# A change to a kernel

A Trainium2 kernel in raw Bass. Each change is traced through the code before it is run; then its result is given, and at the end why.

## The inputs

From the reference program:

~~~python
D_MODEL = 1024
BATCH = 1
SEQ = 512
DEPTH = 2
N_MEM = 256
NORM_EPS = 1e-6
A_HEAD_DIM = 64
A_WIDTH = D_MODEL // 2
A_HEADS = A_WIDTH // A_HEAD_DIM
A_DECAY_LORA = 64
A_ICLR_LORA = 64
A_GATE_LORA = 128
A_COLS = 3 * A_WIDTH + A_DECAY_LORA + A_ICLR_LORA + A_GATE_LORA
A_GN_EPS = 64e-5
B_HEAD_DIM = 64
B_WIDTH = D_MODEL // 2
B_HEADS = B_WIDTH // B_HEAD_DIM
B_COLS = 4 * B_WIDTH
RET_CHUNK = 128
ROPE_BASE = 10000.0
HYB_COLS = A_COLS + B_COLS
C_HEAD_DIM = 64
C_V_DIM = 2 * C_HEAD_DIM
C_HEADS = D_MODEL // C_V_DIM
Q_BLOCK = 128
REL_BUCKETS = 32
REL_MAX_DIST = 128
X_HEADS = 4
X_HEAD_DIM = D_MODEL // X_HEADS
D_FF = 4 * D_MODEL
N_EVEN = (DEPTH + 1) // 2
N_ODD = DEPTH // 2
MEM_LEN = 256
EPS = 1e-6
NEG_INF = -1e30
FORCE_SCORE = 1e4
POOL_WIDTH = D_MODEL // 2
POOL_WINDOWS = (2, 4, 8, 16)
POOL_GROUPS = len(POOL_WINDOWS)
POOL_GROUP_DIM = POOL_WIDTH // POOL_GROUPS
DN_WIDTH = D_MODEL - POOL_WIDTH
DN_HEAD_DIM = 128
DN_HEADS = DN_WIDTH // DN_HEAD_DIM
def setup_inputs(seed=0):
    out = dict(first_inputs(seed))
    for name, value in second_inputs(seed + 1).items():
        if name != "x":
            out[name + "_2"] = value
    return out
def setup_inputs(seed=0):
    import zlib
    import numpy as np
    out = dict(_drawn_inputs(seed))
    spreads = {}
    factors = {'mem_norm_w': 8.0,
     'norm_cross_w': 8.0,
     'rwkv_w2': 5.689,
     'rwkv_ln_w': 6.351,
     'rwkv_ln_b': 4.937,
     'ret_ln_w': 5.169,
     'diff_lq1': 5.17,
     'diff_lq2': 8.0,
     'diff_ln_w': 6.114,
     'a_o_norm_2': 3.269,
     'c_ln_2': 3.265,
     'c_pe_k_2': 8.0,
     'c_pe_v_2': 2.906,
     'xa_ln_2': 8.0,
     'xa_mem_ln_2': 6.455}
    for name, (base, spread) in spreads.items():
        noise = np.random.default_rng([zlib.crc32(name.encode()), seed]).standard_normal(out[name].shape)
        drawn = base * np.exp(spread * noise) if base else spread * noise
        out[name] = jnp.asarray(drawn.astype(out[name].dtype))
    for name, factor in factors.items():
        out[name] = (out[name] * factor).astype(out[name].dtype)
    return out
~~~

## The kernel

This version passes the check below. Parts that the changes do not touch are left out, as marked.

~~~python
from contextlib import ExitStack, contextmanager
from functools import partial
import math
import numpy as np
import concourse.bass as bass
from concourse import mybir
F32 = mybir.dt.float32
F32R = mybir.dt.float32r
ACT = mybir.ActivationFunctionType
ALU = mybir.AluOpType
AX = mybir.AxisListType
P = 128
D = 1024
T = 512
M = 256
KD = D // P
NT = T // P
NM = M // P
# ... lines 19 to 84 left out
    out, at = {}, 0
# ... lines 86 to 89 left out
def constants():
# ... lines 91 to 93 left out
    row, col = (i % CH)[:, None], np.arange(CH)[None, :]
# ... lines 95 to 142 left out
class Signal:
    def __init__(self, sem):
        self.sem, self.total, self.base = sem, 0, 0
# ... lines 146 to 148 left out
    def at(self, n):
        return self.base + n
class Core:
    def __init__(self, nc, ctx, dram):
        self.nc, self.ctx, self.dram = nc, ctx, dram
        self.signals, self.uses = {}, {}
# ... lines 155 to 157 left out
        sb = lambda name, shape, dt=F32: ctx.enter_context(nc.sbuf_tensor(name, shape, dt))
# ... lines 159 to 170 left out
        self.before = self.tri[:, 0, :]
# ... lines 172 to 174 left out
        self.landed = [self.counter(f"weights_landed{s}") for s in range(RAW)]
        self.hi_made = self.counter("weights_hi_made")
        self.lo_made = self.counter("weights_lo_made")
# ... lines 178 to 183 stand in the diff
        return self.signals[name]
    def v(self, name, col=0):
        at = self.vec_at[name][0] + col
        return self.vec[:, at:at + 1]
    @contextmanager
    def memory(self, side="left"):
        with ExitStack() as ctx:
            def sb(name, shape, dt=F32):
                self.uses[name] = self.uses.get(name, 0) + 1
                name = name if self.uses[name] == 1 else f"{name}_{self.uses[name]}"
                return ctx.enter_context(self.nc.sbuf_tensor(name, shape, dt, side=side))
            yield sb
    def begin(self, name):
        s = self.counter(name)
        s.base = s.total
        return s
# ... lines 200 to 207 stand in the diff
    def load_block(self, sp, b, source=None, width=None, at=None):
        if b >= RAW:
            sp.wait_ge(self.lo_made.sem, (b if at is None else at) - RAW + 1)
# ... lines 211 to 235 left out
class Tables:
    def __init__(self, c, signal, *loads):
        self.c, self.loads = c, loads
        self.landed = c.begin(signal)
    def issue(self, sp):
        for dst, name in self.loads:
# ... lines 242 to 248 stand in the diff
        w = width // KD
        n = w // P if form == "T" else n_tok // P
        shapes.append((form, w, tile, n))
        tile += n
    first_tile = c.tile_done.total
# ... lines 254 to 259 left out
    elif side:
        side.start()
        n = (len(blocks) - 2) // 2
        parts = [range(KD * i // n, KD * (i + 1) // n) for i in range(n)]
# ... lines 264 to 270 left out
    with c.stage("linear_tile_taken", "linear_tile_scaled") as (block, taken, scaled):
# ... lines 272 to 291 left out
        def _(pe):
            for i, ((b, _, _), (form, w, t0, n)) in enumerate(zip(blocks, shapes)):
# ... lines 294 to 296 left out
                for j in range(n):
                    t = t0 + j
                    if t >= 4:
                        pe.wait_ge(taken.sem, taken.at(t - 3))
                    if form == "T":
                        out = c.ps[:, t % 4, 0:n_tok]
                        pairs = [(whi[:, k, P * j:P * j + P], x_hi[:, k, :], wlo[:, k, P * j:P * j + P], x_lo[:, k, :])
                                 for k in range(KD)]
                    else:
                        out = c.ps[:, t % 4, 0:w]
# ... lines 307 to 313 stand in the diff
                            norm.parts.wait_lo(pe, n_m // 3)
                        mm = pe.matmul(out, a, x, start=n_m == 0, stop=n_m == len(products) - 1)
# ... lines 316 to 330 left out
        def work(eng, split, evac, side_steps, late_steps, scale, beside_step):
            for i, (form, w, t0, n) in enumerate(shapes):
# ... lines 333 to 341 left out
                for t in range(t0, t0 + n):
                    if late and scale:
                        scale(eng, t, t - t0, form, w)
                    if evac:
                        if late:
                            eng.wait_ge(scaled.sem, scaled.at(t + 1))
                        else:
                            eng.wait_ge(c.tile_done.sem, first_tile + t + 1)
                        evac(eng, t, c.ps[:, t % 4, :], taken)
                if i in side_steps and not side.plan:
                    side_steps[i](eng)
                if beside_step:
# ... lines 354 to 359 stand in the diff
            work(dve, c.make_lo, dve_evac, dve_side, late and (norm.late_sums, lambda dve: None), scale, beside and beside.dve)
class InverseRoots:
    def __init__(self, c, sums, dim, eps, col):
        self.c, self.sums, self.dim, self.eps = c, sums, dim, eps
        self.var, self.std, self.r, self.half, self.rstd = (col[:, i, :] for i in range(5))
        self.summed, self.var_ready, self.root_ready, self.step, self.ready = \
            (c.begin(n) for n in ("sum_ready", "var_ready", "root_ready", "root_step", "rstd_ready"))
# ... lines 367 to 378 left out
class TokenRoots:
    def __init__(self, c, name, sums, dim, eps, col, turn=0):
        self.c, self.sums, self.dim, self.eps, self.turn = c, sums, dim, eps, turn
        self.var, self.std, self.r, self.half, self.rstd = col
        open_signal = c.counter if turn else c.begin
        self.var_ready, self.root_ready, self.step = (open_signal(f"{name}_{part}") for part in ("var_ready", "root_ready", "root_step"))
# ... lines 385 to 396 left out
class Parts:
    def __init__(self, c, src, weight, hi, lo, name="x"):
        self.c, self.src, self.weight, self.hi, self.lo = c, src, weight, hi, lo
        self.hi_ready, self.lo_ready = c.begin(f"{name}_hi_ready"), c.begin(f"{name}_lo_ready")
# ... lines 401 to 403 left out
    def lo_part(self, dve, k):
        hi = self.hi[:, k, :].bitcast(F32)
# ... lines 406 to 415 left out
class Ahead(Parts):
    EARLY = KD - 1
    def __init__(self, c, weight, pair=None, place=None):
        if place is None:
            self.scope = c.memory("right")
            sb = self.scope.__enter__()
            self.room = sb("a_x_hi", [P, KD, T], F32R), sb("a_x_lo", [P, KD, T], F32R), sb("a_both", [P, KD])
        else:
            self.scope, self.room = place.scope, place.room
        hi, lo, self.both = self.room
        self.pair = pair
        super().__init__(c, c.hT, (lambda k: self.both[:, k:k + 1]) if pair else weight, hi, lo, "next_x" if place else "x")
        self.both_ready = c.begin("faded")
    def close(self):
        self.scope.__exit__(None, None, None)
# ... lines 431 to 436 left out
class Squares:
    def __init__(self, c):
        self.c, self.scope = c, c.memory("right")
        self.room = self.scope.__enter__()("a_square", [P, 3, T])
        self.total = self.room[:, 0, :]
        self.made, self.added = c.begin("square_ready"), c.begin("square_added")
    def close(self):
        self.scope.__exit__(None, None, None)
    def place(self, k):
        return self.room[:, 1 + (k - 1) % 2 if k else 0, :]
    def square(self, act, k):
        if k >= 3:
            act.wait_ge(self.added.sem, self.added.at(k - 2))
        act.activation(self.place(k), self.c.hT[:, k, :], ACT.Square).then_inc(self.made.sem, self.made.up())
    def add(self, dve, k):
        dve.wait_ge(self.made.sem, self.made.at(k + 1))
        self.c.link(dve, dve.tensor_tensor(self.total, self.total, self.place(k), ALU.add), self.added)
class Added:
    def __init__(self, c, ahead):
        self.c, self.ahead = c, ahead
    def evac(self, dve, t, psum, done):
# ... lines 458 to 469 left out
    def act(self, act, i):
        added = self.tiles_taken
        for t in (2 * i, 2 * i + 1):
            if t < Ahead.EARLY:
                act.wait_ge(added.sem, added.at(t + 1))
                self.ahead.hi_part(act, t)
                self.ahead.squares.square(act, t)
class Norm:
    POOL, plan = 3, None
# ... lines 479 to 485 stand in the diff
        self.landed, self.square, self.added, self.spread, self.normed, self.hi_ready, self.lo_pool, self.lo_dve = \
            (c.begin(n) for n in ("source_landed", "square_ready", "square_added", "rstd_spread", "norm_ready", "norm_hi_ready",
# ... lines 488 to 494 left out
    def squares(self, tiles, act):
        if self.source is not None and tiles[0] == 0:
            act.wait_ge(self.landed.sem, self.landed.at(16))
        for k in tiles:
            act.activation(self.buf[:, k, 0:self.n_tok], self.src[:, k, :], ACT.Square).then_inc(self.square.sem, self.square.up())
# ... lines 500 to 504 left out
    def sums(self, pe, added=KD - 1):
        pe.wait_ge(self.added.sem, self.added.at(added))
# ... lines 507 to 514 left out
    def lo_part(self, eng, k, done):
        eng.wait_ge(self.hi_ready.sem, self.hi_ready.at(k + 1))
        eng.tensor_tensor(self.lo[:, k, :], self.buf[:, k, 0:self.n_tok], self.hi[:, k, :].bitcast(F32), ALU.subtract).then_inc(done.sem, done.up())
# ... lines 518 to 528 left out
    def hi_parts(self, tiles, act):
        for k in tiles:
            act.wait_ge(self.normed.sem, self.normed.at(k + 1))
            act.activation(self.hi[:, k, :], self.buf[:, k, 0:self.n_tok], ACT.Copy).then_inc(self.hi_ready.sem, self.hi_ready.up())
# ... lines 533 to 538 left out
    def late_row(self, act):
        act.wait_ge(self.spread.sem, self.spread.at(1))
        act.activation(self.row, self.c.ps[:, 5, 0:self.n_tok], ACT.Copy).then_inc(self.row_ready.sem, self.row_ready.up())
# ... lines 542 to 544 left out
    def late_products(self, pe, t):
        if t == 1:
            pe.wait_ge(self.c.tables.sem, 48)
# ... lines 548 to 550 left out
    def emit(self, block, first=None):
# ... lines 552 to 558 left out
    def emit_first(self, block, first):
# ... lines 560 to 567 left out
        def _(dve):
            c.make_lo(dve, first[0], first[2])
            dve.wait_ge(c.source.sem, 32)
            for k in range(KD):
                self.parts.lo_part(dve, k)
            self.opening(dve)
    def emit_parts(self, block, first):
# ... lines 575 to 580 stand in the diff
        def _(dve):
            for k in range(done, KD):
                self.parts.lo_part(dve, k)
    def emit_whole(self, block):
# ... lines 585 to 602 left out
        if self.hi is not None:
            @block.gpsimd
            def _(pool):
                self.lo_parts(pool)
# ... lines 607 to 613 stand in the diff
        dve.tensor_tensor(self.buf[:, 0, :], self.buf[:, 0, :], self.buf[:, 1, :], ALU.add).then_inc(self.added.sem, self.added.up())
    def late_products(self, pe, t):
        if t == 0:
# ... lines 617 to 619 left out
class FinalNorm:
    def __init__(self, c, norm, weight, sum_taken, taken, out):
        self.c, self.norm, self.weight, self.taken, self.out = c, norm, weight, taken, out
        self.sum_taken = lambda k: sum_taken.at(taken + k + 1)
        self.residual = sum_taken
        self.squared, self.added, self.summed, self.spread, self.applied, self.stored = \
            (c.begin(n) for n in ("kk_ready", "kk_summed", "mean_ready", "spread", "normed", "out_stored"))
        col = norm.col
        self.roots = TokenRoots(c, "ret", c.ps[:, 0, 0:NT], D, EPS, [col[:, i, :] for i in range(5)])
    def place(self, k):
        return self.norm.buf[:, 1 + (k - 1) % 2 if k else 0, :]
    def square(self, act, k):
        act.wait_ge(self.residual.sem, self.sum_taken(k))
        if k >= 3:
            act.wait_ge(self.added.sem, self.added.at(k - 2))
        act.activation(self.place(k), self.c.hT[:, k, :], ACT.Square).then_inc(self.squared.sem, self.squared.up())
    def add(self, dve, k):
        total = self.place(0)
        dve.wait_ge(self.squared.sem, self.squared.at(k + 1))
        self.c.link(dve, dve.tensor_tensor(total, total, self.place(k), ALU.add), self.added)
    def finish_pe(self, pe, banks_free):
        c = self.c
        banks_free(pe)
        pe.wait_ge(self.added.sem, self.added.at(KD - 1))
# ... lines 644 to 666 left out
class DoubleNorm(Norm):
    def __init__(self, c, n_tok, first_weight, ahead, buf, buf2, col, row, row1):
        super().__init__(c, c.hT, n_tok, None, ahead.hi, ahead.lo, buf, col, row=row, ahead=ahead)
        self.first_weight, self.buf2, self.row1 = first_weight, buf2, row1
        n = n_tok // P
        self.r12, self.ratio = col[:, 11, 0:n], col[:, 12, 0:n]
        self.cols = [[col[:, 5 * m + i, 0:n] for i in range(5)] for m in range(2)]
# ... lines 674 to 721 left out
def add_to_residual(c):
    def evac(dve, t, psum, done):
        dve.tensor_tensor(c.hT[:, t, :], c.hT[:, t, :], psum, ALU.add).then_inc(done.sem, done.up())
    return evac
class Split:
    late = False
    def __init__(self, c, src, hi, lo):
        self.c, self.src, self.hi, self.lo = c, src, hi, lo
    def emit(self, block, first=None):
        self.parts = Parts(self.c, self.src, None, self.hi, self.lo)
# ... lines 732 to 741 left out
class MixedTokens:
    def __init__(self, c, x_hi, x_lo, sb, scratch):
        self.c, self.x = c, scratch
        self.t_hi, self.t_lo = ([sb(f"mlp_t_{part}{i}", [P, 4, HT], F32R)[:, :, :] for i in range(3)] for part in ("hi", "lo"))
        self.scaled, self.made, self.hi_ready, self.lo_ready = (c.begin(n) for n in ("scaled", "tokens_mixed", "mixed_hi_ready", "mixed_lo_ready"))
        low, high = slice(0, 4), slice(4, 8)
        self.t1, self.t3, self.t2, self.t4 = (scratch[:, k, q] for k, q in ((low, FIRST), (low, SECOND), (high, SECOND), (high, FIRST)))
        self.kept = [self.t1, self.t3, self.t2, self.t4]
        self.parts = [*zip(self.t_hi, self.t_lo), (x_hi[:, low, SECOND], x_lo[:, low, SECOND])]
        plain = lambda k, q: (x_hi[:, k, q], x_lo[:, k, q])
        self.operands = {"b11": plain(low, FIRST), "b21": plain(high, FIRST), "b22": plain(high, SECOND),
                         "t1": self.parts[0], "t3": self.parts[1], "t2": self.parts[2], "t4": self.parts[3]}
# ... lines 754 to 775 left out
def mlp(c, name, following=None, final=None):
# ... lines 777 to 787 left out
    with c.memory() as sb:
        x_hi, x_lo = c.ahead.hi, c.ahead.lo
        norm = SquaredNorm(c, c.ahead, sb("norm_col", [P, 5, NT]), sb("norm_row", [P, T])[:, :])
        room = sb("mlp_u", [P, 8, T])
        u = room[:, 0:4, :]
        u_hi, u_lo = ([sb(f"mlp_u_{part}{i}", [P, 4, T], F32R) for i in range(2)] for part in ("hi", "lo"))
# ... lines 794 to 797 left out
        with c.stage("relu_ready", "u_ready", "u_hi_ready", "u_lo_ready", "sum_taken", "step_hi_made", "step_lo_made", "weights_mixed",
# ... lines 799 to 836 left out
            def _(act):
# ... lines 838 to 854 left out
                def u_part(h, at, shift, p):
                    act.wait_ge(relu_ready.sem, at(lambda g: relu_ready.at(4 * (g + shift) + p + 1)))
                    x, hi = (pieces[p][0], u_place(u_hi, p, h)) if shift else (u[:, p, :], u_hi[0][:, p, :])
# ... lines 858 to 915 left out
            def _(dve):
# ... lines 917 to 947 left out
                def u_part(h, at, shift, p):
                    dve.wait_ge(u_hi_ready.sem, at(lambda g: u_hi_ready.at(4 * (g + shift) + p + 1)))
                    x, hi, lo = (pieces[p][0], u_place(u_hi, p, h), u_place(u_lo, p, h)) if shift else (u[:, p, :], u_hi[0][:, p, :], u_lo[0][:, p, :])
# ... lines 951 to 1039 left out
            def _(pe):
# ... lines 1041 to 1044 left out
                def hidden_first():
                    at = lambda f: f(0)
                    for j in range(2):
                        whi, wlo = weights(at, lambda g: j, KD)
# ... lines 1049 to 1054 stand in the diff
                                pe.matmul(c.ps[:, t, :], whi[:, k, cols], x_hi[:, k, :], start=k == 0, stop=False)
                                pe.matmul(c.ps[:, t, :], wlo[:, k, cols], x_hi[:, k, :], start=False, stop=False)
                                if t == 0:
                                    norm.parts.wait_lo(pe, k)
                                mm = pe.matmul(c.ps[:, t, :], whi[:, k, cols], x_lo[:, k, :], start=False, stop=k == KD - 1)
                            mm.then_inc(c.tile_done.sem, 1)
                            norm.late_products(pe, t)
                def hidden(g, at):
                    for s, (_, _, x) in enumerate(steps):
# ... lines 1064 to 1069 left out
                        elif s == 0:
                            pe.wait_ge(added.sem, at(lambda g: added.at(7 * g)))
                        elif s == 4:
                            pe.wait_ge(copied.sem, at(lambda g: copied.at(g + 1)))
                        elif s > 4:
                            pe.wait_ge(added.sem, at(lambda g: added.at(7 * g + s - 4)))
# ... lines 1076 to 1078 left out
                        hi, lo = mixed.operands[x]
# ... lines 1080 to 1110 left out
                if ending:
                    ending.finish_pe(pe, lambda pe: pe.wait_ge(added.sem, added.at(7 * (G - 1))))
            if ending:
# ... lines 1114 to 1119 stand in the diff
    else:
        c.ahead.close()
def tile_evac(dst, scale=1.0):
    def evac(act, t, psum, done):
        act.activation(dst[:, t, :], psum[:, 0:dst.shape[2]], ACT.Copy, scale=scale).then_inc(done.sem, done.up())
    return evac
class QuarterNorm(Norm):
    def __init__(self, c, weight, x_hi, x_lo, t_hi, t_lo, buf, col):
        super().__init__(c, c.hT, T, weight, x_hi, x_lo, buf, col)
        low, high = slice(0, 4), slice(4, 8)
        self.x11, self.x12, self.x21, self.x22 = (buf[:, k, q] for k, q in ((low, FIRST), (low, SECOND), (high, FIRST), (high, SECOND)))
        plain = lambda k, q: (x_hi[:, k, q], x_lo[:, k, q])
        places = {"b11": (self.x11, *plain(low, FIRST)), "b21": (self.x21, *plain(high, FIRST)), "b22": (self.x22, *plain(high, SECOND)),
                  "t1": (self.x11, *plain(low, SECOND)), "t2": (self.x22, t_hi[0], t_lo[0]), "t3": (self.x12, t_hi[1], t_lo[1]),
                  "t4": (self.x21, t_hi[2], t_lo[2])}
        self.order = ["b11", "b21", "b22", "t2", "t3", "t4", "t1"]
        self.mixes = {3: 3, 4: 2, 5: 4, 6: 1}
        self.places = [places[name] for name in self.order]
        self.operands = {name: places[name][1:] for name in self.order}
    def start(self):
        super().start()
        self.made, self.parts_hi, self.parts_lo = (self.c.begin(n) for n in ("tokens_mixed", "mixed_hi_ready", "mixed_lo_ready"))
# ... lines 1142 to 1156 left out
    def hi_quarters(self, which, act):
        for n in which:
            if n < 3:
                act.wait_ge(self.normed.sem, self.normed.at((4, 8, 8)[n]))
            else:
                act.wait_ge(self.made.sem, self.made.at(self.mixes[n]))
            act.activation(self.places[n][1], self.places[n][0], ACT.Copy).then_inc(self.parts_hi.sem, self.parts_hi.up())
    def lo_quarters(self, which, dve):
        for n in which:
            src, hi, lo = self.places[n]
            dve.wait_ge(self.parts_hi.sem, self.parts_hi.at(n + 1))
            dve.tensor_tensor(lo, src, hi.bitcast(F32), ALU.subtract).then_inc(self.parts_lo.sem, self.parts_lo.up())
    def mix(self, dve, out, a, b):
        dve.tensor_tensor(out, a, b, ALU.subtract).then_inc(self.made.sem, self.made.up())
# ... lines 1171 to 1175 left out
    def mix_first(self, dve):
        dve.wait_ge(self.parts_lo.sem, self.parts_lo.at(1))
# ... lines 1178 to 1180 left out
    def mix_others(self, dve):
        dve.wait_ge(self.made.sem, self.made.at(1))
        self.mix(dve, self.x12, self.x22, self.x12)
        dve.wait_ge(self.parts_lo.sem, self.parts_lo.at(3))
        dve.wait_ge(self.made.sem, self.made.at(2))
# ... lines 1186 to 1192 stand in the diff
    tops = [blocks[2 * n][0] for n in range(units)]
    for n in range(units):
        c.tiles_end += [base + 7 * n + 5, base + 7 * n + 7]
    steps = [(0, 0, "b11"), (0, 1, "b21"), (1, 0, "t2"), (1, 1, "t3"), (0, 0, "t4"), (1, 0, "t1"), (1, 1, "b22")]
    operands = quarters.operands
    s1 = [quarters.x22, quarters.x11]
    first_product, sums = quarters.x12[:, 0:2, :], [quarters.x12[:, 2:4, :], quarters.x21[:, 0:2, :], quarters.x21[:, 2:4, :]]
    with c.stage("step_hi_made", "step_lo_made", "weights_mixed", "copied", "products_added") as (block, step_hi, step_lo, weights_mixed, copied, added):
# ... lines 1201 to 1209 left out
        def landed(eng, b):
            eng.wait_ge(c.landed[b % RAW].sem, 16 * (b // RAW + 1))
# ... lines 1212 to 1219 left out
        def _(act):
# ... lines 1221 to 1232 left out
            quarters.hi_quarters((5, 6), act)
            for n in range(units):
                step_part(n, 2)
# ... lines 1236 to 1241 stand in the diff
                    step_part(n, s)
                following = tops[n] + 2
                if following < len(c.blocks):
                    c.make_hi(act, following, c.blocks[following][2])
        @block.vector
        def _(dve):
# ... lines 1248 to 1261 left out
            def add(n, out, a, s, known=0):
                dve.wait_ge(c.tile_done.sem, base + 7 * n + s + 1)
                if known:
                    dve.wait_ge(added.sem, added.at(7 * n + known))
                dve.tensor_tensor(out, a, product(n, s), ALU.add).then_inc(added.sem, added.up())
            def first_mixes(n):
                a11, _, a21, a22, _ = factors(n)
                landed(dve, tops[n] + 1)
# ... lines 1270 to 1275 stand in the diff
                if n == 0:
                    mix(n, 2, a11, s1[n], a11, ALU.subtract)
# ... lines 1278 to 1285 left out
                if n:
                    dve.wait_ge(added.sem, added.at(7 * n))
                add(n, sums[0], first_product, 2)
                if n == 0:
                    quarters.lo_quarters((6,), dve)
                    dve.wait_ge(quarters.parts_lo.sem, quarters.parts_lo.at(7))
# ... lines 1292 to 1306 left out
        def _(pe):
            for n in range(units):
                for s, (_, _, x) in enumerate(steps):
# ... lines 1310 to 1312 left out
                        pe.wait_ge(step_lo.sem, step_lo.at(4 * n + s - 1))
                    if s == 4:
# ... lines 1315 to 1322 stand in the diff
                        place = product(n, s)[:, i, :]
                        cols = slice(P * i, P * i + P)
                        for k in range(4):
                            pe.matmul(place, whi[:, k, cols], hi[:, k, :], start=k == 0, stop=False)
                            pe.matmul(place, wlo[:, k, cols], hi[:, k, :], start=False, stop=False)
                            mm = pe.matmul(place, whi[:, k, cols], lo[:, k, :], start=False, stop=k == 3)
# ... lines 1329 to 1334 stand in the diff
    with c.memory() as sb2:
        mem_norm = Norm(c, sb2("x_mem", [P, KD, M]), M, mem_weight, m_hi, m_lo, sb2("norm_buf", [P, KD, M]), sb2("norm_col", [P, 5, NM]),
                        source=c.dram[mem_name])
        linear(c, out_name, x_hi, x_lo, T, ["T"] * 4, dve_evac=add_to_residual(c), norm=Split(c, y, x_hi, x_lo), side=mem_norm)
    kT = sb("x_kT", [P, KD, M])
    v = sb("x_v", [P, NM, D])
    def kv_evac(act, t, psum, done):
        if t < KD:
            ins = act.activation(kT[:, t, :], psum[:, 0:M], ACT.Copy, scale=1 / 16)
        else:
            b, i = divmod(t - KD, NM)
            ins = act.activation(v[:, i, 256 * b:256 * b + 256], psum[:, 0:256], ACT.Copy)
        ins.then_inc(done.sem, done.up())
    qT = y
# ... lines 1349 to 1363 stand in the diff
    prob = [sb(f"x_prob{i}", [P, 2, M]) for i in range(2)]
    probT = [sb(f"x_probT{i}", [P, NM, Q]) for i in range(2)]
    neg_max, total, inv = (sb(n, [P, 2, 2]) for n in ("x_neg_max", "x_total", "x_inv"))
    with c.stage("scores_ready", "max_ready", "exp_ready", "inv_ready", "probs_ready", "turned", "turned_taken", "o_ready",
# ... lines 1368 to 1373 left out
        def _(pe):
            def score(n):
# ... lines 1376 to 1381 stand in the diff
                                       start=k == 0, stop=k == 1)
                mm.then_inc(scores.sem, scores.up())
            def turn_probs(n):
                pe.wait_ge(probs.sem, probs.at(n + 1))
                if n >= 2:
                    pe.wait_ge(turned_taken.sem, turned_taken.at(n - 1))
# ... lines 1388 to 1391 left out
            def values(n):
                h, _ = units[n]
# ... lines 1394 to 1399 stand in the diff
                                       start=m == 0, stop=m == NM - 1)
                mm.then_inc(o_ready.sem, o_ready.up())
# ... lines 1402 to 1411 left out
        def _(act):
            def exp(n):
# ... lines 1414 to 1419 left out
                ins.then_inc(exp_ready.sem, exp_ready.up())
            def take_o(n):
                h, q = units[n]
                act.wait_ge(o_ready.sem, o_ready.at(n + 1))
                act.activation(o_hi[:, 2 * h:2 * h + 2, q], O(n), ACT.Copy).then_inc(o_hi_ready.sem, o_hi_ready.up())
            exp(0)
            for n in range(len(units)):
# ... lines 1427 to 1429 left out
                if n >= 2:
                    act.wait_ge(o_ready.sem, o_ready.at(n - 1))
                act.activation(probT[n % 2][:, :, :], ST(n), ACT.Copy).then_inc(turned_taken.sem, turned_taken.up())
# ... lines 1433 to 1437 left out
        def _(dve):
# ... lines 1439 to 1441 left out
            def normalise(n):
                dve.wait_ge(exp_ready.sem, exp_ready.at(n + 1))
                c.link(dve, dve.reciprocal(inv[:, n % 2, :], total[:, n % 2, :]), inv_ready)
                dve.tensor_tensor(prob[n % 2][:, :, :], prob[n % 2][:, :, :], bc(inv[:, n % 2, :], 2, M), ALU.mult) \
                   .then_inc(probs.sem, probs.up())
            def o_rest(n):
                h, q = units[n]
# ... lines 1449 to 1454 stand in the diff
            for n in range(len(units)):
                if n + 2 <= last:
                    row_max(n + 2)
                if n + 1 <= last:
                    normalise(n + 1)
                if n >= 2:
# ... lines 1461 to 1466 stand in the diff
    dim_ones = c.ones if heads == 1 else c.head_ones
    with c.memory() as sb, c.stage("mean_ready", "centered", "square_ready", "rstd_spread", "norm_ready", "gated") as \
            (block, mean, centered, square, spread, normed, gated):
        col = sb("head_col", [P, 5, N])
# ... lines 1471 to 1524 left out
def diff_mixer(c, cross):
    H, lam_init = 8, 0.8 - 0.6 * math.exp(-0.3)
    with c.memory() as sb:
        o = sb("d_o", [P, H, T])
        gain = sb("d_gain", [P, 1])
        with c.memory() as sb2:
            qT, kT = sb2("d_qT", [P, H, T]), sb2("d_kT", [P, H, T])
# ... lines 1532 to 1534 left out
            def evac(act, t, psum, done):
# ... lines 1536 to 1543 left out
            with c.memory() as sb3:
                x_hi, x_lo = c.ahead.hi, c.ahead.lo
                linear(c, "diff", x_hi, x_lo, T, ["T"] * 8 + ["N"] * 4, act_evac=evac,
                       norm=Norm(c, c.hT, T, None, x_hi, x_lo, o, sb3("norm_col", [P, 5, NT]), row=sb3("norm_row", [P, T])[:, :], ahead=c.ahead),
                       beside=DiffTables(c, sb3, bias, neg_lam, gain, H, lam_init))
# ... lines 1549 to 1551 left out
class DiffTables:
    FLIPS = 7
    def __init__(self, c, sb, bias, neg_lam, gain, H, lam_init):
        self.c, self.bias, self.neg_lam, self.gain, self.H, self.lam_init = c, bias, neg_lam, gain, H, lam_init
        self.bucket, self.table, self.rows, self.flip = sb("d_bucket", [33, T + P]), sb("d_table", [33, H]), sb("d_rows", [H, T + P]), sb("d_flip", [P, P])
        self.lam4 = sb("d_lam4", [P, 4, HD])
        self.lam_dot, self.lam_exp = sb("d_lam_dot", [P, 2]), sb("d_lam_exp", [P, 2])
        self.row_set, self.table_landed, self.rows_ready, self.rows_copied, self.rows_stored, self.bias_landed, self.flipped, self.taken_act, \
            self.taken_dve, self.lam_prod, self.lam_dot_ready, self.lam_exp_ready, self.lam_ready = \
            (c.begin(n) for n in ("mask_row_set", "table_landed", "rows_ready", "rows_copied", "rows_stored", "bias_landed", "bias_flipped",
                                  "bias_taken_act", "bias_taken_dve", "lam_prod_ready", "lam_dot_ready", "lam_exp_ready", "lam_ready"))
# ... lines 1563 to 1593 left out
    def act(self, act, i):
        c = self.c
        if i == 2:
            for n in range(2):
                act.wait_ge(self.rows_ready.sem, self.rows_ready.at(n + 1))
                act.activation(self.rows[:, 320 * n:320 * n + 320], c.ps[0:self.H, 6 + n, 0:320], ACT.Copy).then_inc(self.rows_copied.sem, self.rows_copied.up())
        elif i == 4:
            act.wait_ge(self.lam_dot_ready.sem, self.lam_dot_ready.at(1))
            act.activation(self.lam_exp[:, :], self.lam_dot[:, :], ACT.Exp).then_inc(self.lam_exp_ready.sem, self.lam_exp_ready.up())
        elif i >= self.FLIPS and 2 * (i - self.FLIPS) < self.H:
            h = 2 * (i - self.FLIPS)
            act.wait_ge(self.flipped.sem, self.flipped.at(h + 1))
            act.activation(self.bias[:, h, :], c.ps[:, 6, :], ACT.Copy).then_inc(self.taken_act.sem, self.taken_act.up())
# ... lines 1607 to 1623 left out
def diff_core(c, sb, qT, kT, v, y, bias, neg_lam, gain, H):
    blocks = list(reversed(range(NT)))
    units = [(i, h) for i in blocks for h in range(H)]
    last = len(units) - 1
    prob = [sb(f"d_prob{n}", [P, 2, T]) for n in range(3)]
    attnT = [sb(f"d_attnT{n}", [P, T]) for n in range(2)]
    neg_max, total = (sb(n, [P, 3, 2]) for n in ("d_neg_max", "d_total"))
    inv, ratio = sb("d_inv", [P, 4, 2]), sb("d_ratio", [P, 3, 1])
    o, square = sb("d_o_tok", [P, NT, H * P]), sb("d_square", [P, H * P])
    sums, col = sb("d_sums", [P, NT * H]), sb("d_col", [P, 5, NT * H])
# ... lines 1634 to 1897 left out
class RwkvKeys:
    def __init__(self, c, sb, sh, a, kk, lw, cum, e, f, lora, rest, chunk_decay, mixed, tables):
        self.c, self.sh, self.k, self.gd, self.a, self.kk, self.lw, self.cum, self.e, self.f = c, sh, sh[:, 4:8, :], sh[:, 13, :], a, kk, lw, cum, e, f
        self.lora, self.rest, self.chunk_decay, self.mixed, self.tables = lora, rest, chunk_decay, mixed, tables
        self.pick, self.spreads = sb("r_head_pick", [P, 4, 8]), sb("r_head_spread", [8, 4, P])
        self.head_tables = Tables(c, "head_tables_landed", (self.pick[:, :, :], "head_pick"), (self.spreads[:, :, :], "head_spread"))
        self.var, self.std, self.root0, self.half = (e[0:8, n, :] for n in range(4))
        self.inv = self.std
        self.tanh, self.lora_done, self.sigmoid, self.squared, self.summed, self.var_ready, self.root, self.step, self.inv_ready, self.spread, \
            self.factor, self.exp_ready = \
            (c.begin(n) for n in ("tanh_ready", "lora_done", "sigmoid_ready", "kk_ready", "kk_summed", "kk_var_ready", "kk_root_ready", "step",
                                  "inv_ready", "spread", "gained", "exp_ready"))
# ... lines 1910 to 1968 left out
    def dve(self, dve, i):
        c, step, exp_ready = self.c, self.step, self.exp_ready
# ... lines 1971 to 2004 left out
def rwkv_mixer(c, y):
    y_a = y[:, 0:4, :]
    with c.memory() as sb:
        sh = sb("r_sh", [P, 14, T])
        lora, g2 = sb("r_lora", [P, HALF]), sb("r_g2", [P, HALF])
        tables = Tables(c, "lora_landed", (lora[:, :], "rwkv_lora"), (g2[:, :], "rwkv_g2"))
# ... lines 2011 to 2014 left out
        with c.memory() as sb2:
            x_hi, x_lo = sb2("r_x_hi", [P, KD, T], F32R), sb2("r_x_lo", [P, KD, T], F32R)
            PAD = 2
# ... lines 2018 to 2111 left out
def rwkv_chunks(c, sb, r, k, a, kk, tok_a, tok_b, tok_k, tok_v, chunk_decay, work, spare, free):
    H = 8
# ... lines 2114 to 2188 left out
    last = len(chunks) - 1
# ... lines 2190 to 2260 left out
    def __init__(self, c, tables, q, k, rotary, swap, xi, zeta, other, kz, qx):
        self.c, self.tables, self.q, self.k, self.rotary, self.swap, self.xi, self.zeta = c, tables, q, k, rotary, swap, xi, zeta
        self.other, self.kz, self.qx = other, kz, qx
        self.swapped, self.part, self.rotated, self.turned, self.kz_ready = (c.begin(n) for n in ("swapped", "sin_part", "rotated", "turned", "kz_ready"))
    def sp(self, sp, i):
        pass
    def act(self, act, i):
        pass
    def pe(self, pe, i):
        c, taken = self.c, self.c.signals["linear_tile_taken"]
# ... lines 2271 to 2304 left out
def retention_mixer(c, y_b):
    H = 8
# ... lines 2307 to 2310 left out
        tables = Tables(c, "ret_tables_landed", (rotary[:, :, :], "rotary"), (swap[:, :], "swap"), (dmat[:, :, :], "ret_dmat"),
                        (xi[:, :, :], "ret_xi"), (zeta[:, :], "ret_zeta"), (decay[:, :], "ret_decay"))
# ... lines 2313 to 2333 left out
        sums, col = sb("t_sums", [P, NT, H]), sb("t_col", [P, NT, 5, H])
# ... lines 2335 to 2447 left out
class Pooling:
    PAD = 16
    def __init__(self, c, y_pool, u, s1, s2, inv, edge, w, norm):
        self.c, self.x, self.u, self.s1, self.s2, self.inv, self.edge, self.w, self.norm = c, y_pool, u, s1, s2, inv, edge, w, norm
        self.tables = Tables(c, "nsa_tables_landed", (inv[:, :, :], "pool_inv"), (w[:, :, :], "pool_w"))
        self.step, self.x_ready, self.done, self.scaled = (c.begin(n) for n in ("step", "x_ready", "y_done", "scaled"))
# ... lines 2454 to 2462 left out
    def act(self, act, i):
        if i == 6:
            for g in range(4):
                act.wait_ge(self.done.sem, self.done.at(g + 1))
                act.activation(self.x[:, g, :], self.c.ps[:, 4 + g, :], ACT.Copy, scale=self.c.v("a_pool_scale_2", g)).then_inc(self.scaled.sem, self.scaled.up())
    def dve(self, dve, i):
        c, step, PAD, taken = self.c, self.step, self.PAD, self.c.signals["linear_tile_taken"]
# ... lines 2470 to 2489 left out
def pool_delta_mixer(c, y):
    H, W = 4, 4
    y_dn = y[:, 4:8, :]
    with c.memory() as sb:
# ... lines 2494 to 2497 left out
        with c.memory() as sb2:
            x_hi, x_lo = c.ahead.hi, c.ahead.lo
            RING, PAD = 3, Pooling.PAD
# ... lines 2501 to 2570 left out
def delta_prepare(c, sb, ab, q, k, v, d, d_beta, tok_w, tok_v, tok_k, chunk_decay, carry, q_root):
    H, N = 4, T // CH
# ... lines 2573 to 2703 left out
def delta_chunks(c, sb, work, q, tT, attnT, u0, wT, tok_w, tok_v, tok_k, chunk_decay, carry, q_root, o_buf, gate, y):
    H = 4
# ... lines 2706 to 2735 left out
    square, sums, col = sb("g_square", [P, 2, 2, P]), sb("g_sums", [P, 2 * T // CH]), sb("g_o_col", [P, 5, 2 * T // CH])
# ... lines 2737 to 2740 left out
        last = len(chunks) - 1
# ... lines 2742 to 2747 left out
        at = lambda hh: slice(P * hh, P * hh + P)
# ... lines 2749 to 2905 left out
    def __init__(self, c, sb, tables, w1, w2, any_key, kvc, q, gates, gates_by_token, ckT, cv, cprobT):
        self.c, self.tables, self.w1, self.w2, self.any_key, self.kvc, self.q = c, tables, w1, w2, any_key, kvc, q
        self.gates, self.gates_by_token, self.ckT, self.cv, self.cprobT = gates, gates_by_token, ckT, cv, cprobT
        self.n = NSA_GROUPS * N_CMP
        self.pe_out, self.hidden = sb("n_pe_out", [P, 2]), sb("n_hidden", [P, 2, self.n])
        self.row = NSA_HEADS * N_CMP
        self.room = sb("n_cprob", [P, NT * self.row + CH])
        self.prob = self.room[:, 0:NT * self.row]
        self.by_head = self.prob.rearrange("p (m k) -> p m k", k=N_CMP)
        self.top, self.coef = sb("n_ctop", [P, NT * NSA_HEADS]), sb("n_ccoef", [P, NT * NSA_HEADS])
        self.bias_table = Tables(c, "cmp_bias_landed", (self.prob, "cmp_bias"))
        self.pad_set, self.pe_taken, self.hidden_done, self.hidden_ready, self.cmp_done, self.cmp_taken, self.scores, self.logits, self.step, self.shifted, \
            self.exp_ready, self.gates_turned, self.gates_ready, self.probs, self.turned, self.taken_act, self.taken_dve = \
            (c.begin(n) for n in ("pad_set", "pe_taken", "hidden_done", "hidden_ready", "cmp_done", "cmp_taken", "cmp_scores", "logits_ready", "step", "shifted",
                                  "exp_ready", "gates_turned", "gates_ready", "probs_ready", "turned", "taken_act", "taken_dve"))
# ... lines 2921 to 2924 left out
        c, n, taken = self.c, self.n, self.tiles_taken
# ... lines 2926 to 3043 left out
    last = len(units) - 1
# ... lines 3045 to 3047 left out
    neg_max, total, inv = (sb(n, [P, 3, 4]) for n in ("n_neg_max", "n_total", "n_inv"))
    at = lambda s, m: slice(2 * m + s, 2 * m + s + 1)
# ... lines 3050 to 3183 left out
        c.source, c.tables = c.begin("source_landed"), c.begin("tables_landed")
# ... lines 3185 to 3213 left out
    parts = []
    for blocks in weight_plan().values():
        for name, layer, row, nk, col, n, padded in blocks:
# ... lines 3217 to 3231 left out
    tiles = lambda a: np.ascontiguousarray(a[0].T.reshape(KD, P, -1).transpose(1, 0, 2))
# ... lines 3233 to 3250 left out
def build(nc, shapes, stop=99):
    dram = {}
    for name, shape in shapes.items():
        dram[name] = nc.dram_tensor(f"in_{name}", shape, F32, kind="ExternalInput").ap()
    dram["bias_rows"] = nc.dram_tensor("bias_rows", (8, T + P), F32, kind="Internal").ap()
    dram["out"] = nc.dram_tensor("out_h", (P, KD, T), F32, kind="ExternalOutput").ap()
# ... lines 3257 to 3266 left out
~~~

## The check

Each version is built for the chip and then run in the instruction-level simulator with its race detector on. The run must end, and the outputs must be finite and agree with the reference within bounds. A version can fail by a data race, a semaphore race, a deadlock, NaN or inf, wrong values, a read of memory that it has not written, or a refusal by the build. The simulator fills memory that was never written with NaN and refuses most reads of bytes that still belong to an earlier tile.

## Change 1, to the kernel above

~~~diff
--- before.py
+++ after.py
@@ -178,6 +178,7 @@
         self.tile_done = self.counter("linear_tile_done")
         self.tiles_end = []
         self.loaded = 0
+        self.chain, self.block = ExitStack(), None
     def counter(self, name):
         if name not in self.signals:
             self.signals[name] = Signal(self.ctx.enter_context(self.nc.semaphore(name)))
@@ -200,8 +201,16 @@
     @contextmanager
     def stage(self, *names):
         signals = [self.begin(n) for n in names]
-        with self.nc.Block() as block:
-            yield (block, *signals)
+        if self.block:
+            yield (self.block, *signals)
+        else:
+            with self.nc.Block() as block:
+                yield (block, *signals)
+    def open_chain(self):
+        self.block = self.chain.enter_context(self.nc.Block())
+    def close_chain(self):
+        self.block = None
+        self.chain.close()
     def link(self, eng, ins, done):
         ins.then_inc(done.sem, done.up())
         eng.wait_ge(done.sem, done.total)
@@ -242,7 +251,7 @@
             sp.dma_start(dst, self.c.dram[name]).then_inc(self.landed.sem, self.landed.up(16))
     def wait(self, eng):
         eng.wait_ge(self.landed.sem, self.landed.at(16 * len(self.loads)))
-def linear(c, name, x_hi, x_lo, n_tok, forms, act_evac=None, dve_evac=None, norm=None, side=None, tables=None, beside=None):
+def linear(c, name, x_hi, x_lo, n_tok, forms, act_evac=None, dve_evac=None, norm=None, side=None, tables=None, beside=None, start=None):
     blocks = c.where[name]
     shapes, tile = [], 0
     for (b, _, width), form in zip(blocks, forms):
@@ -307,7 +316,11 @@
                         pairs = [(x_hi[:, k, P * j:P * j + P], whi[:, k, :], x_lo[:, k, P * j:P * j + P], wlo[:, k, :])
                                  for k in range(KD)]
                     products = [m for a, x, al, xl in pairs for m in ((a, x), (al, x), (a, xl))]
+                    if start and t < 4:
+                        start.pe_bank(pe, t)
                     for n_m, (a, x) in enumerate(products):
+                        if start and t == 0 and n_m % 3 == 0:
+                            start.pe_input(pe, n_m // 3)
                         if norm and t == 0 and n_m % 3 == 0:
                             norm.parts.wait_hi(pe, n_m // 3)
                         elif norm and t == 0 and n_m % 3 == 2:
@@ -354,6 +367,8 @@
                     beside_step(eng, i)
         @block.scalar
         def _(act):
+            if start:
+                start.act(act)
             work(act, c.make_hi, act_evac, act_side, late and (norm.late_roots, norm.late_row), None, beside and beside.act)
         @block.vector
         def _(dve):
@@ -479,7 +494,7 @@
     def __init__(self, c, src, n_tok, weight, out_hi, out_lo, buf, col, source=None, row=None, ahead=None):
         self.late, self.row, self.ahead = row is not None, row, ahead
         self.c, self.src, self.weight, self.hi, self.lo, self.buf, self.source = c, src, weight, out_hi, out_lo, buf, source
-        self.n_tok, self.col = n_tok, col
+        self.n_tok, self.col, self.tiles_taken = n_tok, col, None
     def start(self):
         c = self.c
         self.roots = InverseRoots(c, c.ps[:, 4, 0:self.n_tok // P], D, EPS, self.col)
@@ -575,6 +590,8 @@
         c, done = self.c, Ahead.EARLY if self.ahead else 0
         @block.scalar
         def _(act):
+            if self.tiles_taken:
+                act.wait_ge(self.tiles_taken.sem, self.tiles_taken.at(KD))
             for k in range(done, KD):
                 self.parts.hi_part(act, k)
         @block.vector
@@ -607,7 +624,9 @@
 class SquaredNorm(Norm):
     def __init__(self, c, ahead, col, row):
         super().__init__(c, c.hT, T, None, ahead.hi, ahead.lo, ahead.squares.room, col, row=row, ahead=ahead)
+        self.tiles_taken = c.counter("linear_tile_taken")
     def square_last(self, act):
+        act.wait_ge(self.added.sem, self.added.at(0))
         act.activation(self.buf[:, 1, :], self.src[:, KD - 1, :], ACT.Square).then_inc(self.square.sem, self.square.up())
     def add_last(self, dve):
         dve.wait_ge(self.square.sem, self.square.at(1))
@@ -1049,6 +1068,7 @@
                         for i in range(2):
                             t = 2 * j + i
                             cols = slice(P * i, P * i + P)
+                            pe.wait_ge(norm.tiles_taken.sem, norm.tiles_taken.at(KD - 3 + t))
                             for k in range(KD):
                                 if t == 0:
                                     norm.parts.wait_hi(pe, k)
@@ -1114,6 +1134,7 @@
                 @block.sync
                 def _(sp):
                     ending.finish_sp(sp)
+    c.close_chain()
     c.ahead.squares.close()
     if following:
         c.ahead = ahead
@@ -1186,7 +1207,7 @@
         self.mix(dve, self.x22, self.x22, self.x11)
         dve.wait_ge(self.made.sem, self.made.at(3))
         self.mix(dve, self.x21, self.x21, self.x22)
-def linear_by_quarters(c, name, quarters, out):
+def linear_by_quarters(c, name, quarters, out, tiles_taken, kv_tiles):
     blocks = c.where[name]
     units = len(blocks) // 2
     base = c.tile_done.total
@@ -1236,6 +1257,8 @@
                 step_part(n, 3)
                 if n:
                     act.wait_ge(added.sem, added.at(7 * n))
+                else:
+                    act.wait_ge(quarters.parts_lo.sem, quarters.parts_lo.at(5))
                 act.wait_ge(c.tile_done.sem, base + 7 * n + 1)
                 act.activation(first_product, product(n, 0), ACT.Copy).then_inc(copied.sem, copied.up())
                 for s in (4, 5, 6):
@@ -1270,6 +1293,8 @@
                 mix(n, 0, s1[n], a21, a22, ALU.add)
                 landed(dve, tops[n])
                 mix(n, 1, a21, a11, a21, ALU.subtract)
+            dve.wait_ge(quarters.made.sem, quarters.made.at(4))
+            dve.wait_ge(quarters.parts_lo.sem, quarters.parts_lo.at(5))
             first_mixes(0)
             for n in range(units):
                 a11, a12, _, _, _ = factors(n)
@@ -1315,8 +1340,10 @@
                         pe.wait_ge(copied.sem, copied.at(n + 1))
                     elif s > 4:
                         pe.wait_ge(added.sem, added.at(7 * n + s - 4))
-                    if n == 0 and s in (4, 5):
-                        pe.wait_ge(quarters.parts_lo.sem, quarters.parts_lo.at(s + 2))
+                    if n == 0 and s < 4:
+                        pe.wait_ge(tiles_taken.sem, tiles_taken.at(kv_tiles - 3 + s))
+                    if n == 0:
+                        pe.wait_ge(quarters.parts_lo.sem, quarters.parts_lo.at(quarters.order.index(x) + 1))
                     whi, wlo = half(c.whi, n, s), half(c.wlo, n, s)
                     hi, lo = operands[x]
                     for i in range(2):
@@ -1329,6 +1356,7 @@
                     mm.then_inc(c.tile_done.sem, c.tile_done.up())
 def output_and_cross(c, sb, out_name, y, cross):
     l, mem_name, mem_weight, weight, mlp_weight = cross
+    c.open_chain()
     name = f"x{l}"
     x_hi, x_lo = sb("x_hi", [P, KD, T], F32R), sb("x_lo", [P, KD, T], F32R)
     m_hi, m_lo = sb("x_m_hi", [P, KD, M], F32R), sb("x_m_lo", [P, KD, M], F32R)
@@ -1349,15 +1377,44 @@
     with c.memory() as sb2:
         t_hi, t_lo = ([sb2(f"q_t_{part}{i}", [P, 4, HT], F32R)[:, :, :] for i in range(3)] for part in ("hi", "lo"))
         quarters = QuarterNorm(c, weight, x_hi, x_lo, t_hi, t_lo, sb2("norm_buf", [P, KD, T]), sb2("norm_col", [P, 5, NT]))
-        linear(c, name + "_kv", m_hi, m_lo, M, ["T"] * 4 + ["N"] * 4, act_evac=kv_evac, side=quarters)
-        linear_by_quarters(c, name + "_q", quarters, qT)
+        linear(c, name + "_kv", m_hi, m_lo, M, ["T"] * 4 + ["N"] * 4, act_evac=kv_evac, side=quarters, start=MemoryReady(c, mem_norm))
+        linear_by_quarters(c, name + "_q", quarters, qT, c.counter("linear_tile_taken"), KD + 4 * NM)
     with c.memory() as sb2:
-        cross_core(c, sb2, qT, kT, v, x_hi, x_lo)
+        o_ready = cross_core(c, sb2, qT, kT, v, x_hi, x_lo, c.counter("products_added"))
     c.ahead = Ahead(c, mlp_weight)
     c.ahead.squares = Squares(c)
     added = Added(c, c.ahead)
-    linear(c, name + "_o", x_hi, x_lo, T, ["T"] * 4, dve_evac=added.evac, beside=added)
-def cross_core(c, sb, qT, kT, v, o_hi, o_lo):
+    linear(c, name + "_o", x_hi, x_lo, T, ["T"] * 4, dve_evac=added.evac, beside=added, start=o_ready)
+class MemoryReady:
+    def __init__(self, c, norm):
+        self.norm, self.taken = norm, c.counter("linear_tile_taken")
+        self.tiles = self.taken.total
+        self.hi, self.lo_pool, self.lo_dve = norm.hi_ready.total, norm.lo_pool.total, norm.lo_dve.total
+    def parts(self, eng):
+        eng.wait_ge(self.norm.hi_ready.sem, self.hi)
+        eng.wait_ge(self.norm.lo_pool.sem, self.lo_pool)
+        eng.wait_ge(self.norm.lo_dve.sem, self.lo_dve)
+    def pe_bank(self, pe, t):
+        pe.wait_ge(self.taken.sem, self.tiles - 3 + t)
+    def pe_input(self, pe, k):
+        if k == 0:
+            self.parts(pe)
+    def act(self, act):
+        self.parts(act)
+        act.wait_ge(self.taken.sem, self.tiles)
+class HeadsReady:
+    def __init__(self, exp_ready, turned_taken, o_lo_ready, last):
+        self.exp_ready, self.turned_taken, self.o_lo_ready, self.last = exp_ready, turned_taken, o_lo_ready, last
+    def pe_bank(self, pe, t):
+        if t < 2:
+            pe.wait_ge(self.exp_ready.sem, self.exp_ready.at(self.last + t))
+        else:
+            pe.wait_ge(self.turned_taken.sem, self.turned_taken.at(self.last + t - 2))
+    def pe_input(self, pe, k):
+        pe.wait_ge(self.o_lo_ready.sem, self.o_lo_ready.at(2 * (k // 2) + 2))
+    def act(self, act):
+        pass
+def cross_core(c, sb, qT, kT, v, o_hi, o_lo, q_added):
     Q = T // 2
     units = [(h, slice(Q * i, Q * i + Q)) for h in range(4) for i in range(2)]
     last = len(units) - 1
@@ -1376,6 +1433,7 @@
                 h, q = units[n]
                 if n >= 2:
                     pe.wait_ge(exp_ready.sem, exp_ready.at(n - 1))
+                pe.wait_ge(q_added.sem, q_added.at((7, 7, 7, 7, 8, 14, 11, 12)[n]))
                 for i in range(2):
                     for k in range(2):
                         mm = pe.matmul(S(n)[:, i, :], qT[:, 2 * h + k, q.start + P * i:q.start + P * i + P], kT[:, 2 * h + k, :],
@@ -1394,6 +1452,8 @@
                 pe.wait_ge(turned_taken.sem, turned_taken.at(n + 1))
                 if n >= 2:
                     pe.wait_ge(o_lo_ready.sem, o_lo_ready.at(n - 1))
+                else:
+                    pe.wait_ge(q_added.sem, q_added.at(14))
                 for e in range(2):
                     for m in range(NM):
                         mm = pe.matmul(O(n)[:, e, :], v[:, m, 256 * h + P * e:256 * h + P * e + P], probT[n % 2][:, m, :],
@@ -1449,6 +1509,7 @@
                 dve.wait_ge(o_hi_ready.sem, o_hi_ready.at(n + 1))
                 dve.tensor_tensor(o_lo[:, 2 * h:2 * h + 2, q], O(n), o_hi[:, 2 * h:2 * h + 2, q].bitcast(F32), ALU.subtract) \
                    .then_inc(o_lo_ready.sem, o_lo_ready.up())
+            dve.wait_ge(q_added.sem, q_added.at(14))
             row_max(0)
             row_max(1)
             normalise(0)
@@ -1461,6 +1522,7 @@
                     o_rest(n - 2)
             o_rest(last - 1)
             o_rest(last)
+    return HeadsReady(exp_ready, turned_taken, o_lo_ready, last)
 def head_norm(c, y, n, heads, dim, eps, buf, center=False, gain=None, gate=None, out=None):
     w = P // heads
     N = n * NT * heads
~~~

### Trace

1. The diff, hunk by hunk.
- Core: `chain` and `block`; `stage` yields the open chain block, so per-stage block ends vanish between `open_chain` and `close_chain`.
- `linear`: new `start`, with `pe_bank` for t < 4, `pe_input` for t == 0, and `start.act`.
- Norm: `tiles_taken` attribute; `emit_parts` makes ACT wait for `tiles_taken.at(KD)`.
- SquaredNorm: takes the `linear_tile_taken` counter; `square_last` waits `added.at(0)`.
- mlp: PE waits `at(KD - 3 + t)` in `hidden_first`; `close_chain` at the end.
- `linear_by_quarters`: waits on `parts_lo`, `made` and `tiles_taken`.
- `output_and_cross`: opens the chain, passes MemoryReady and HeadsReady.
- `cross_core`: waits on `q_added`; returns HeadsReady.

2. Can one block hold several stages? `emit_parts` declares `@block.scalar` on the block that `linear` declares it on again, so repeated sections are already used and append per engine. `begin` sets `s.base = s.total`, so counts continue. `ExitStack.close` on an empty stack does nothing. The plumbing holds.

3. Output linear to kv linear, PSUM. The output has 1024 columns in four "T" blocks, so n = 2 and 8 tiles; banks are t % 4 and tiles 4..7 hold banks 0..3. MemoryReady is built as an argument, after the output linear and before kv's `begin`, so `self.tiles` is the absolute total after 8 tiles. `pe_bank` waits `self.tiles - 3 + t`: t = 0 needs tile 4 taken, t = 3 needs tile 7 taken. Each bank is free before it is rewritten.

4. Is SBUF reuse ordered there? x_mem (8 KiB) and norm_buf (8 KiB) are freed and kT and v (8 KiB each) can take those bytes. ACT writes them in `kv_evac`, but `start.act` first waits for hi_ready, lo_pool and lo_dve totals. Those finish after every read of x_mem and norm_buf, since a hi part follows `normed` and the lo part reads buf. The totals are captured before `side.start()` begins the same names again. PE's `pe_input` at k = 0 waits for the same three, covering m_hi and m_lo.

5. QuarterNorm reads hT, which DVE updates. ACT's squares come after `act.wait_ge(self.taken.sem, self.tiles)`, so all 8 residual tiles are in. DVE's and PE's work on the norm follows those squares. x_hi is rewritten by ACT only after all output tiles were computed; x_lo by DVE after the hi part. Could `linear_tile_taken` be met by mixed increments? DVE raises it in the output linear and ACT in kv only after reaching `self.tiles`, so the increments do not interleave. Banks 4 and 5 of the side norm are reused only after PE waited for mem_norm's parts.

6. kv to quarters. kv_tiles = 8 + 4·2 = 16. PE at n = 0, s < 4 waits 13 + s, that is, tile 12 + s in bank s. s = 3 waits for all 16, so kT and v are complete before any later PE work. Operand waits: order is b11, b21, b22, t2, t3, t4, t1; steps give 1, 2, 4, 5, 6, 7, 3. The old s + 2 gave 6 and 7 at s = 4, 5; same numbers.

7. Do the new scratch waits deadlock? DVE waits made 4 and parts_lo 5 before writing s1[0] = x22. With `hi_quarters((5, 6), act)` opening ACT's part here, parts 0 to 4 come earlier. ACT waits parts_lo 5 before overwriting first_product in x12, whose t3 is index 4. parts_lo 7 comes on DVE after `add(n, sums[0], first_product, 2)`, needing only product 2, while PE waits for 7 at s = 5. No cycle appears. New whi halves by ACT come after ACT itself evacuated all 16 kv tiles, so kv's matmuls have completed; DVE's lo halves are in lines left out.

8. Is the tuple `(7, 7, 7, 7, 8, 14, 11, 12)` right? The seven steps are Winograd's form. The adds that fit are: 1 C11 (product 1), 2 U2 (product 2), 3 U3 (3), 4 C21 (4), 5 C22 (5), 6 U4 (5), 7 C12 (6). PE's waits, `added.at(7 * n + s - 4)`, agree: s = 5 after add 1, s = 6 after add 2. Unit 1 gives qT tiles 4..7. Head 2 first half is C11: 8. Head 2 second half is C12: 14. Head 3 first half is C21: 11; second half C22: 12. Heads 0 and 1 need at most 7. All eight match.

9. Does S(0) collide with unit 1's products still being read by DVE? `product` and `S` are in lines left out. The printed waits fit unit 1 in the upper four banks: s < 4 is guarded only for n = 0, and `values` waits 14 for n < 2, where O would take those banks. The PSUM page of the Trainium skill makes two engines on one bank and quadrant an error, so this rests on that layout; nothing printed contradicts it.

10. cross_core's SBUF may lie on t_hi and norm_buf. DVE waits added 14 before `row_max(0)`; ACT's exp follows the max, probT follows the turn, and o_hi in x_hi follows `o_ready`. Added 14 implies all products finished, so PE's reads of x_hi are over.

11. cross_core to the o linear, last = 7. Bank 0: exp_ready.at(7), unit 6; bank 1: at(8), unit 7; banks 2 and 3: turned_taken at 7 and 8. This is the n % 2 pairing. `pe_input` k = 7 waits o_lo 8; k = 0 waits 2, both halves of head 0. A first finished o tile therefore implies cross_core is over, which orders ACT's early hi parts and squares in the right-hand memory.

12. o linear to mlp. hidden_first waits 5 + t for t 0..3: o tile 4 + t in bank t. ACT waits 8 before hi part 7 reads hT[:, 7]. `added.at(0)` equals the base after the early adds, so buf[:, 1] is free: place(5) is slot 1 and its add is counted. DVE's lo part follows hi_ready. mlp's memory overlays x_hi and x_lo, but u and the row follow PE work queued behind the o matmuls, and the mixed tokens follow ACT's wait for 8; the tensor engine page of the Trainium skill says matmuls complete in program order. Where `square_last` stands against the ACT wait is in lines left out.

13. Weighing. Each removed barrier on the printed lines has a matching wait with the right count. The riskiest access is PE's score(0) into its bank while unit 1 is still being added; `q_added.at(7)` together with `q_added.at(14)` in `values` closes it under the layout those waits imply. The left-out mlp and product lines keep some doubt. The forecast is a pass.

Verdict before the run: it passes the check (chance of passing: 73 in 100).

### Result

The version passed the check. It also gave the right result on a Trainium2 chip.

## Why change 1 passed

A near version deadlocked:

~~~text
DeadlockException: Deadlock detected!
simulate(): machine quiescent with 7 timeline(s) still parked — deadlock:
  Core 0: ACT waits for an instruction of its own.
  The program has branches, so an instruction said to be still to come may never run.
  Core 0: ACT is stuck at I-5571 (EventSemaphore, just before kernel.py:233): norm_hi_ready (Sem136) is 8 and must be >= 16. ACT I-11586 (Activation, kernel.py:547) would add 1, but comes 585 instructions after this wait, on the same engine; 23 more instructions would add to it.
[cut]
~~~

From that version to this one:

~~~diff
--- before.py
+++ after.py
@@ -1390,8 +1390,9 @@
         self.norm, self.taken = norm, c.counter("linear_tile_taken")
         self.tiles = self.taken.total
+        self.hi, self.lo_pool, self.lo_dve = norm.hi_ready.total, norm.lo_pool.total, norm.lo_dve.total
     def parts(self, eng):
-        eng.wait_ge(self.norm.hi_ready.sem, self.norm.hi_ready.at(KD))
-        eng.wait_ge(self.norm.lo_pool.sem, self.norm.lo_pool.at(Norm.POOL))
-        eng.wait_ge(self.norm.lo_dve.sem, self.norm.lo_dve.at(KD - Norm.POOL))
+        eng.wait_ge(self.norm.hi_ready.sem, self.hi)
+        eng.wait_ge(self.norm.lo_pool.sem, self.lo_pool)
+        eng.wait_ge(self.norm.lo_dve.sem, self.lo_dve)
     def pe_bank(self, pe, t):
         pe.wait_ge(self.taken.sem, self.tiles - 3 + t)
~~~

The weak place is the block end that used to separate the output linear from the kv linear. `MemoryReady` replaces it with waits on `mem_norm`'s semaphores. By the code, `counter` returns one `Signal` per name, and `begin` sets `s.base = s.total` on that shared object. The kv linear runs `side.start()` for `quarters`, whose `Norm` start begins `norm_hi_ready` again. Anything asked through `at` afterwards counts from the new norm's base.

The near version called `self.norm.hi_ready.at(KD)` inside `parts`, while the kv linear was being emitted. `mem_norm` had already made 8, so the base was 8 and the wait became 8 + 8 = 16. The message says exactly this: `norm_hi_ready` "is 8 and must be >= 16", with ACT I-11586, the next increment, 585 instructions later on ACT itself. ACT waited for its own later work.

`self.hi, self.lo_pool, self.lo_dve = norm.hi_ready.total, norm.lo_pool.total, norm.lo_dve.total` runs in the constructor. That is an argument of `linear`, so it is evaluated before `side.start()`. The hi wait is then 8, which `mem_norm` alone meets. `self.tiles = self.taken.total` is saved early in the same way. The version passed the simulator and gave the right result on a chip.

The trace in hindsight. The forecast was right. Step 4 decided it: "The totals are captured before `side.start()` begins the same names again", the point the near version broke.

Step 7 is false in "needing only product 2": that add also reads `first_product`, which ACT copies from product 0 after the `parts_lo` wait of 5. Both come without waiting for `parts_lo` 7, so no cycle follows.

Step 8's list of adds was inferred from left-out lines, as was step 9's bank layout. Step 5's claim on banks 4 and 5 and its place for the squares also rest on left-out lines. The pass, with the right result on the chip, settles the order in these places for this program; it does not show which left-out line gives it.

To carry over. When a block end is replaced by waits on an earlier stage's semaphores, check whether a later `begin` of the same name moves the base before `at` is evaluated; a total saved beforehand stays right.
